# A change to a kernel

A Trainium2 kernel in raw Bass. Each change is traced through the code before it is run; then its result is given, and at the end why.

## The inputs

From the reference program:

~~~python
D_MODEL = 1024
BATCH = 1
SEQ = 512
DEPTH = 1
MIX_WIDTH = D_MODEL
ATTN_WIDTH = MIX_WIDTH // 2
SSM_WIDTH = MIX_WIDTH - ATTN_WIDTH
HEAD_DIM = 64
N_HEADS = ATTN_WIDTH // HEAD_DIM
DILATED_BRANCHES = ((128, 1), (512, 4), (2048, 16))
BLOCK = 128
SSM_GROUP = 16
N_SSM_GROUPS = SSM_WIDTH // SSM_GROUP
STATE_DIM = 64
D_FF = 2816
IN_WIDTH = 3 * ATTN_WIDTH + SSM_WIDTH
NORM_EPS = 1e-6
DT_MIN = 1e-3
DT_MAX = 1e-1
DEPTH_2 = 2
D_MIX = D_MODEL
D_POOL = D_MIX // 2
D_HGRN = D_MIX - D_POOL
POOL_WINDOWS = (2, 4, 8, 16)
N_POOL_GROUPS = len(POOL_WINDOWS)
POOL_GROUP_DIM = D_POOL // N_POOL_GROUPS
HGRN_HEADS = 4
HGRN_HEAD_DIM = D_HGRN // HGRN_HEADS
CHUNK = 64
D_IN = D_POOL + 4 * D_HGRN
D_FF_2 = ((8 * D_MODEL // 3 + 127) // 128) * 128
ALPHA = (2.0 * DEPTH_2) ** 0.25
BETA = (8.0 * DEPTH_2) ** -0.25
LN_EPS = 1e-5
RMS_EPS = 1e-6
_drawn_inputs = setup_inputs
def setup_inputs(seed=0):
    out = dict(first_inputs(seed))
    for name, value in second_inputs(seed + 1).items():
        if name != "x":
            out[name + "_2"] = value
    return out
def setup_inputs(seed=0):
    import zlib
    import numpy as np
    out = dict(_drawn_inputs(seed))
    spreads = {}
    factors = {'a_re': 64.0,
     'b_glu': 8.0,
     'ffn2_post_g': 3.235,
     'pool_scale_2': 8.0,
     'hgrn_norm_g_2': 24.543,
     'b_re': 2.845,
     'b_im': 2.882,
     'c_re': 2.846,
     'c_im': 2.725}
    for name, (base, spread) in spreads.items():
        noise = np.random.default_rng([zlib.crc32(name.encode()), seed]).standard_normal(out[name].shape)
        drawn = base * np.exp(spread * noise) if base else spread * noise
        out[name] = __import__('jax').numpy.asarray(drawn.astype(out[name].dtype))
    for name, factor in factors.items():
        out[name] = (out[name] * factor).astype(out[name].dtype)
    return out
~~~

## The kernel

This version passes the check below. Parts that the changes do not touch are left out, as marked.

~~~python
import math
import concourse.bass as bass
from concourse import mybir
P = 128
T = 512
D = 1024
KD = D // P
NF = 2816 // P
F32 = mybir.dt.float32
F32R = mybir.dt.float32r
U8 = mybir.dt.uint8
ALU = mybir.AluOpType
ACT = mybir.ActivationFunctionType
AX_X = mybir.AxisListType.X
MUL, ADD, SUB = ALU.mult, ALU.add, ALU.subtract
ALPHA = 4.0 ** 0.25
# ... lines 17 to 22 stand in the diff
TURN = 3
LEVELS = (0, 1, 2, 4, 8, 16, 32, 64)
COLS = {}
_at = 0
for _name, _n in (("ident", 128), ("g_f1pre", 8), ("g_f1post", 8), ("g_mpre", 8), ("g_mpost", 8),
                  ("g_f2pre", 8), ("g_f2post", 8), ("ln_g", 48), ("ln_b", 48), ("pool_scale", 8),
                  ("lb", 8), ("hg", 2), ("b_glu", 4), ("a_re", 16), ("a_im", 16), ("log_dt", 16),
# ... lines 30 to 41 left out
for _name, _n in (("f1", FFN_TILES), ("f1 out", OUT_TILES), ("m1", MIX1), ("m1 out", MIX1_OUT), ("f2", FFN_TILES),
# ... lines 43 to 46 left out
                  ("b1", FFN_TILES), ("b1 out", OUT_TILES)):
# ... lines 48 to 50 left out
def stream_plan():
# ... lines 52 to 60 left out
    def rows(name, nk, nn):
# ... lines 62 to 84 left out
    def then_inc(self, *a):
        return self
# ... lines 87 to 90 left out
class Steps:
# ... lines 92 to 98 left out
    def sem(self, name):
        if name not in self.sems:
            self.sems[name] = self.nc.alloc_semaphore(name)
        return self.sems[name]
    def done(self, name, *keys, empties=()):
        n = self.count[name] = self.count.get(name, 0) + 1
        if self.counting:
            for key in keys:
                assert key not in self.value, key
                self.value[key] = (name, n)
            for use in empties:
                self.emptied.setdefault(use, []).append((name, n))
        return self.sem(name), 1
    def at(self, key):
        if self.counting:
            return None, 0
        name, n = self.value[key]
        return self.sem(name), n
    def latest(self, name):
        return self.sem(name), self.count.get(name, 0)
    def empty(self, use):
        if self.counting or use is None:
            return []
        return [(self.sem(name), n) for name, n in self.emptied[use]]
class Banks:
# ... lines 124 to 126 left out
        self.before = {}
        self.held = set()
        self.turn = 0
    def take(self, use, hold=False):
        if use in self.of:
            return
        while self.turn % 8 in self.held:
            self.turn += 1
        i = self.turn % 8
        self.turn += 1
        self.of[use], self.before[use], self.had[i] = i, self.had[i], use
        if hold:
            self.held.add(i)
    def let_go(self, use):
        self.held.discard(self.of[use])
def build(nc, x_d, w_d, cst_d, s5_d, att_d, msk_d, out_d):
    n_units = w_d.shape[0]
    S = Steps(nc)
    B = Banks()
    top = [1152]
    def at(name, shape, dt, offset=None):
        size = math.prod(shape[1:]) * (1 if dt == U8 else 4)
        if offset is None:
            offset = top[0]
            top[0] += (size + 31) // 32 * 32
        return nc.alloc_sbuf_tensor_at(name, list(shape), dt, offset=offset)
# ... lines 153 to 163 left out
    whi = at("whi", [P, NS, 1024], F32R)
    o_w = top[0]
    wraw = at("wraw", [P, NS, 1024], F32)
    wlo = at("wlo", [P, NS, 1024], F32R, o_w)
# ... lines 168 to 177 left out
    Rb = at("Rb", [P, T], F32)
# ... lines 179 to 184 left out
    colf = at("colf", [P, 6, 4], F32)
# ... lines 186 to 205 left out
    Y, _ = ar("Y", [P, KD, T], F32)
# ... lines 207 to 210 left out
    PT, _ = ar("PT", [P, 4, T], F32)
# ... lines 212 to 217 left out
    XS, _ = ar("XS", [P, 64, 2, 16], F32)
# ... lines 219 to 228 left out
    FT, _ = ar("FT", [P, 4, T], F32)
    TT, _ = ar("TT", [P, 4 * T], F32)
# ... lines 231 to 235 left out
    PA, _ = ar("PA", [P, 2, 16 + T], F32)
# ... lines 237 to 240 left out
    def bank(use):
        return bank_t[B.of.get(use, 0)]
    def c(name, i=None, n=1):
        a, b = COLS[name]
        return cst[:, a:b] if i is None else cst[:, a + i:a + i + n]
    ident = c("ident")
    def f32(ap):
        return ap.bitcast(F32)
    landed = [S.sem(f"weights{i}") for i in range(NS)]
# ... lines 250 to 255 stand in the diff
    score = tmp[0:4] + [acc, sq]
    NEXT = {"f1": "m1", "m1": "f2", "f2": "a0", "a0": "h0", "h0": "b0", "b0": "a1", "a1": "h1", "h1": "b1"}
    def tensor_program(pe):
# ... lines 259 to 265 stand in the diff
            h = u % NS
            return whi[:, h, t * P:(t + n) * P], wlo[:, h, t * P:(t + n) * P], ends
        def open_bank(use, hold=False):
            B.take(use, hold) if S.counting else None
            for sem, n in S.empty(B.before[use]):
                pe.wait_ge(sem, n)
            return bank(use)
        def signal(ins, keys):
            if keys:
                ins.then_inc(*S.done("matmul", *keys))
        def mm3(b, sh, sl, mh, ml, start, stop, keys):
            pe.matmul(b, sh, mh, start=start, stop=False)
            pe.matmul(b, sl, mh, start=False, stop=False)
            signal(pe.matmul(b, sh, ml, start=False, stop=stop), keys)
        def gemm_group(use, fresh, keys=(), mid=None, idle=0, moving=(Hh, Hl), keep=False):
            mh, ml = moving
            B.take((use, 0), True), B.take((use, 1), True), B.take((use, 2), True), B.take((use, 3), True)
            bs = [bank((use, i)) for i in range(4)]
            tiles = [None] * 4
            keep_on(open_bank((use, 0)), idle)
            for i in range(4):
                hi, lo, ends = tiles[i] = tile()
                if fresh and i == 0:
                    pe.wait_ge(*S.at(("Hh", fresh, 0)))
                if i:
                    open_bank((use, i))
                pe.matmul(bs[i][:, :], hi, mh[:, 0, :], start=True, stop=False)
                pe.matmul(bs[i][:, :], lo, mh[:, 0, :], start=False, stop=False)
            if fresh:
                pe.wait_ge(*S.at(("Hl", fresh, 0)))
            for i in range(4):
                hi, lo, ends = tiles[i]
# ... lines 298 to 300 left out
            for k in range(1, KD):
                last = k == KD - 1
                if fresh and k < FIRST:
                    pe.wait_ge(*S.at(("Hh", fresh, k)))
                    for i in range(4):
                        hi, lo, ends = tiles[i] = tile()
# ... lines 307 to 309 left out
                    for i in range(4):
                        hi, lo, ends = tiles[i]
                        signal(pe.matmul(bs[i][:, :], hi, ml[:, k, :], start=False, stop=False), ends)
                else:
# ... lines 314 to 316 left out
                    for i in range(4):
                        hi, lo, ends = tile()
# ... lines 319 to 325 left out
        def gemm_tokens(use, toks, fresh, mid, idle=0, moving=(Hh, Hl)):
# ... lines 327 to 330 left out
            for k in range(KD):
                hi, lo, ends = tile(4)
                last = k == KD - 1
# ... lines 334 to 348 left out
        def row(use, nk, mh, ml, hk, lk, fresh, keys=(), mid=None):
            b = open_bank(use, True)
            for k in range(nk):
                hi, lo, ends = tile()
# ... lines 353 to 360 left out
        def half_rows(st, hk, lk, mid=None):
            mh, ml = hi_lo.get(st, (Hh, Hl))
            for nb in range(4):
                b = open_bank((st, "row", nb), True)
                for k in range(4):
                    hi, lo, ends = tile()
# ... lines 367 to 372 left out
        def rest_rows(st, hk, lk, mid=None):
            mh, ml = hi_lo.get(st, (Hh, Hl))
            for nb in range(4):
                b = bank((st, "row", nb))
                for k in range(4, 8):
                    hi, lo, ends = tile()
# ... lines 379 to 391 left out
        def keep_on(b, n):
            for _ in range(n):
                pe.matmul(b[:, :], identr[:, :], identr[:, :].unsqueeze(1).to_broadcast([P, 4, P]), start=True,
                          stop=True, skip_group_check=True)
        def col_sums(src, b, first, keys, perm=False):
# ... lines 397 to 402 left out
        def spread(slot, use, made, idle=0):
            b = open_bank(use)
            keep_on(b, idle)
            pe.wait_ge(*S.at(made))
            for m in range(4):
                ins = pe.matmul(b[:, m * P:(m + 1) * P], colf[:, slot, m:m + 1].to_broadcast([P, P]), ident, start=True,
                                stop=True, skip_group_check=True)
            signal(ins, (("full", use),))
        def rms_cols(tag, perm=False):
            b = open_bank((tag, "cols"))
            for name, src in (("acc", acc), ("sq", sq)):
                pe.wait_ge(*S.at((name, tag)))
                for p_ in range(2 if perm else 1):
                    last = name == "sq" and p_ == (1 if perm else 0)
                    col_sums(src[:, :], b, name == "acc" and not p_, (("full", (tag, "cols")),) if last else (), p_ == 1)
        def rms_mid(st, perm=False):
            def mid(k):
                if k == KD - 2:
                    rms_cols(st, perm)
                if k == KD - 1:
                    spread(0, (st, "rms"), ("spread", st))
# ... lines 424 to 428 left out
        def bank_squares(st, k):
            if 0 < k < KD - 1 and S.counting:
                B.take((st, "square", k))
        def out_rms(st, rows):
            for nb in rows:
                bank_squares(st, nb)
            post_norm(st)
        def post_norm(st):
            rms_cols((st, "post"))
            spread(0, (st, "post rms"), ("spread", (st, "post")), 3)
            B.take((st, "x", 0)), B.take((st, "x", 1))
        def ffn_out_rows(st, mid=None):
# ... lines 441 to 443 left out
                yield nb
        def out_ln(st, nk, rows):
            for nb in rows(ln_mid(st, nk)):
                late = nk == KD
                if nb == 3 + late:
                    for k in range(4 + late):
# ... lines 450 to 456 stand in the diff
            col_sums(sq[:, :], bank((st, "sum zz")), False, (("full", (st, "sum zz")),))
            spread(1, (st, "mean"), ("spread", (st, "mean")))
# ... lines 459 to 464 stand in the diff
                    b = open_bank((st, "centre"))
                    pe.wait_ge(*S.at(("z", st, 1)))
                    col_sums(zsum[:, :], b, True, (("full", (st, "centre")),))
                if (nb, k) == ((3, nk // 2 + 1) if nk > KD else (3, 7)):
                    spread(0, (st, "mu"), ("spread", (st, "mu")))
                if nb == 7 and k == nk - 2:
                    for name, src, ready in (("sum z", zsum, ("z", st, 6)), ("sum zz", acc, ("acc", st))):
                        b = open_bank((st, name), True)
                        pe.wait_ge(*S.at(ready))
                        col_sums(src[:, :], b, True, ())
            return mid
        def mixer_1():
            rms = rms_mid("m1", True)
            gemm_tokens("u", lambda h, k, m: h[:, k, m::4], "m1", rms, 9, (Mh, Ml))
            def turn_u(q):
                b = open_bank(("turn u", q))
                for s in range(4):
                    g = 8 * q + 2 * s
                    ins = pe.transpose(b[:, s * P:(s + 1) * P], U2[:, g:g + 2, :, :], ident)
                signal(ins, (("full", ("turn u", q)),))
# ... lines 485 to 529 left out
            def values(d):
# ... lines 531 to 536 left out
                for sb in range(tb + 1):
                    for e in range(2):
                        h = 2 * hp + e
                        ins = pe.matmul(b[64 * e:64 * e + 64, tb * P:(tb + 1) * P], Vt[:, sb, 64 * h:64 * h + 64],
                                        PT[:, (2 * d + e) % 4, sb * P:(sb + 1) * P], start=tb == 0, stop=sb == tb,
                                        skip_group_check=True)
# ... lines 543 to 600 left out
        def mixer_2(st):
# ... lines 602 to 616 left out
            def level(li):
                for h in range(4):
# ... lines 619 to 627 left out
                    for m in range(4):
                        s = slice(m * P, (m + 1) * P)
                        ins = pe.matmul(b[:, s], KS[:, h, s], QP[:, h, s], start=True, stop=True,
                                        skip_group_check=True)
                    signal(ins, (("full", use),))
            def far(n):
                for h in range(4):
# ... lines 635 to 639 left out
                    for a in range(2):
                        if n == P:
                            s, d = slice(2 * a * P, (2 * a + 1) * P), slice((2 * a + 1) * P, (2 * a + 2) * P)
                            ins = pe.matmul(b[:, a * P:(a + 1) * P], KS[:, h, s], QP[:, h, d], start=True, stop=True,
                                            skip_group_check=True)
# ... lines 645 to 692 left out
            for g in range(4):
                b = open_bank((st, "pool", g))
                hi, lo, ends = tile()
# ... lines 696 to 732 left out
    def scalar_program(act):
        next_hi = [0]
# ... lines 735 to 737 left out
        def hi(u):
            next_hi[0] = u + 1
            act.wait_ge(landed[u % NS], 16 * (u // NS + 1))
            act.activation(whi[:, u % NS, :], wraw[:, u % NS, :], ACT.Copy).then_inc(*S.done("weights_hi", ("hi", u)))
        def table(func):
            act.activation(epsc[:, 3:4], epsc[:, 0:1], func)
        def split_hi(st, k, src, scale=1.0):
# ... lines 745 to 767 left out
        def rms_mid(st, k, n=4):
# ... lines 769 to 785 left out
        def ffn(st, rms, arena_free, side=None, tmp_free=()):
            for j in range(0, NF, 2):
# ... lines 788 to 813 left out
                for i in range(2):
                    act.wait_ge(*S.at(("product", st, j + i)))
                    act.activation(Ah[:, j + i, :], tmp[2 + i][:, :], ACT.Copy).then_inc(
# ... lines 817 to 819 left out
        def square(st, k, src):
            for sem, n in S.empty(B.before.get((st, "square", k))):
                act.wait_ge(sem, n)
            act.activation(bank((st, "square", k))[:, :], src, ACT.Square).then_inc(
                *S.done("squares", ("square", st, k)))
        def out_rms(st, nk, ends, y_free, before):
            for nb in range(KD):
# ... lines 827 to 833 left out
                if nb == KD - 1:
                    table(ACT.Sqrt)
                    act.wait_ge(*S.at(("full", (before, "cols"))))
# ... lines 837 to 840 left out
                act.activation(Y[:, nb, :], row, ACT.Copy).then_inc(
                    *S.done("rows_out", ("Y", st, nb), empties=[(st, "row", nb)]))
                if nb < KD - 1:
                    act.wait_ge(*S.at(("Y", st, nb)))
                if nb == 0:
                    act.wait_ge(*S.at(("full", (before, "cols"))))
                    act.activation(acc[:, :], Y[:, nb, :], ACT.Square).then_inc(
# ... lines 848 to 850 left out
        def post_norm(st, then, g, small_free):
# ... lines 852 to 854 left out
            for k in range(KD):
# ... lines 856 to 862 left out
                if k == 4:
                    hi_to(START[then] + 8)
        def out_ln(st, nk, ends, then, li, acc_free, used):
            late = nk == KD
            for nb in range(KD):
                if nb == 3 + late:
# ... lines 869 to 873 left out
                    act.activation(MUb[:, :], bank((st, "mu"))[:, :], ACT.Copy).then_inc(
                        *S.done("scales", ("mu", st), empties=[(st, "mu")]))
# ... lines 876 to 878 left out
                if nb == 3 + late:
                    act.wait_ge(*S.at(("Y centred", st, 0)))
                    act.wait_ge(*S.at(acc_free))
                    act.activation(acc[:, :], Y[:, 0, :], ACT.Square).then_inc(*S.done("squares", ("acc 0", st)))
                    for k in range(1, 4):
                        act.wait_ge(*S.at(("Y centred", st, k)))
                        square(st, k, Y[:, k, :])
                if nb > 3:
                    act.wait_ge(*S.at(("Y", st, nb)))
                    if nb < KD - 1:
                        square(st, nb, Y[:, nb, :])
                    else:
                        act.activation(sq[:, :], Y[:, nb, :], ACT.Square).then_inc(*S.done("squares", ("sq", st)))
            act.wait_ge(*S.at(("variance", st)))
            act.activation(small[:, 12:16], small[:, 8:12], ACT.Sqrt, bias=epsc[:, 1:2]).then_inc(
                *S.done("roots", ("root", st)))
            if then:
                hi_to(START[then])
                act.wait_ge(*S.at(("H free", st)))
            for k in range(KD):
                lg, lb_ = c("ln_g", li * 8 + k), c("ln_b", li * 8 + k)
                act.wait_ge(*S.at(("normed", st, k)))
                if then:
                    act.activation(Hh[:, k, :], Y[:, k, :], ACT.Identity, scale=lg, bias=lb_).then_inc(
                        *S.done("moving_hi", ("Hh", then, k)))
                act.activation(X[:, k, :], Y[:, k, :], ACT.Identity, scale=lg, bias=lb_).then_inc(
# ... lines 905 to 910 stand in the diff
                return sp5[:, i, :]
            act.activation(S_(0), c("log_dt"), ACT.Exp).then_inc(*S.done("s5_act", "dt"))
            yield
            act.wait_ge(*S.at("dt a"))
            act.activation(S_(3), S_(1), ACT.Exp).then_inc(*S.done("s5_act", "magnitude"))
            yield
            yield
            act.wait_ge(*S.at("angle"))
            act.activation(S_(6), S_(5), ACT.Sin, scale=0.5).then_inc(*S.done("s5_act", "sine"))
            act.activation(S_(7), S_(5), ACT.Sin, scale=-0.5, bias=epsc[:, 2:3]).then_inc(*S.done("s5_act", "cosine"))
# ... lines 921 to 923 left out
            for g2 in range(2):
                for ri, src in enumerate((Bre, Bim)):
                    dst = B2.rearrange("p (a g n) -> p a g n", g=2, n=16)[64 * ri:64 * ri + 64, :, g2, :]
                    act.activation(dst, src[64 * g2:64 * g2 + 64, :, :], ACT.Copy).then_inc(
# ... lines 928 to 931 left out
        def turn_w(q):
            act.wait_ge(*S.at(("full", ("turn w", q))))
            for s in range(2):
                src = bank(("turn w", q))[:, s * 256:(s + 1) * 256].rearrange("p (r g q) -> p g r q", r=2, g=2)
                ins = act.activation(W1[:, 2 * q + s, :, :, :], src, ACT.Copy)
            ins.then_inc(*S.done("s5_act", ("W1 act", q), empties=[("turn w", q)]))
        def mixer_1():
# ... lines 939 to 946 left out
            for m in range(4):
                act.activation(U2[:, :, m, :], bank(("u", m))[:, :].rearrange("p (g n) -> p g n", n=16), ACT.Copy,
                               scale=rcol[:, 4 + m:5 + m]).then_inc(*S.done("s5_act", ("U2", m), empties=[("u", m)]))
            def turn_u(q):
                act.wait_ge(*S.at(("full", ("turn u", q))))
                for e in range(2):
                    src = bank(("turn u", q))[64 * e:64 * e + 64, :].rearrange("p (g j s) -> p g j s", g=4, s=2)
# ... lines 954 to 963 left out
            def lags(q):
                act.wait_ge(*S.at(("full", ("lags", q))))
                act.activation(Kr[:, 4 * q:4 * q + 4, :], bank(("lags", q))[:, :].rearrange("p (s n) -> p s n", s=4),
                               ACT.Copy).then_inc(*S.done("s5_act", ("Kr", q), empties=[("lags", q)]))
            for k in range(KD):
# ... lines 969 to 971 left out
                if k == KD - 1:
                    act.wait_ge(*S.at(("full", "v")))
                    for m in range(4):
                        act.activation(Vt[:, m, :], bank(("v", m))[:, :], ACT.Copy, scale=rcol[:, m:m + 1]).then_inc(
# ... lines 976 to 983 left out
            def attention():
                for d in range(-2, 16):
                    for u in (2 * d + 2, 2 * d + 3):
                        if 0 <= u < len(units):
# ... lines 988 to 991 left out
                            act.activation(s, s, ACT.Copy, scale=rcol[:, o + 2:o + 3]).then_inc(
# ... lines 993 to 1063 left out
        def mixer_2(l, st, arena_free, before):
# ... lines 1065 to 1078 left out
            for h in range(4):
                act.activation(QP[:, h, :], bank(((st, "q"), h))[:, :], ACT.Copy, scale=P ** -0.5).then_inc(
# ... lines 1081 to 1084 left out
            for m in range(4):
                act.activation(V2[:, m, :], bank(((st, "v"), m))[:, :], ACT.Copy).then_inc(
# ... lines 1087 to 1091 left out
            for g in range(4):
                act.activation(U3[:, g, 16:16 + T], bank(((st, "u"), g))[:, :], ACT.Copy).then_inc(
# ... lines 1094 to 1105 left out
            def outputs(h):
                use = (st, "outputs", h)
                act.wait_ge(*S.at(("full", use)))
                act.activation(Oh[:, h, :], bank(use)[:, :], ACT.Copy).then_inc(*S.done("rows_out", ("Oh raw", st, h)))
                act.wait_ge(*S.at(("full", (before, "sum zz") if h < 2 else (st, "head cols", h - 2))))
# ... lines 1111 to 1117 left out
            def pooled_split(g):
# ... lines 1119 to 1121 left out
                act.activation(Ph[:, g, :], tmp[g][:, :], ACT.Copy).then_inc(*S.done("moving_hi", ("Ph", st, g)))
# ... lines 1123 to 1157 left out
                split_hi(so, 4 + h, tmp[h][:, :])
                if h == 1:
                    hi_to(p + 4 + 7)
            hi_to(p + 4 + 15)
            ends = [p + 20 + 4 * (nb + 1) if nb < 4 else p + 36 + KD * (nb - 3) for nb in range(KD)]
            out_ln(so, KD, ends, NEXT[st], 3 * l + 1, ("full", (st, "head cols", 2)), None)
        def row_ends(st):
# ... lines 1165 to 1176 stand in the diff
                hi(2)
        side = s5_small()
        ffn("f1", True, (), side)
        out_rms("f1", NF, row_ends("f1"), ["masks kept"], "f1")
        post_norm("f1", "m1", "g_mpre", ("recip", "f1"))
        mixer_1()
        ffn("f2", True, (("H free", "m1o"),))
        out_rms("f2", NF, row_ends("f2"), [("post a", "m1o")], "f2")
        post_norm("f2", "a0", None, ("recip", "f2"))
        for l in range(2):
            a, h, b = f"a{l}", f"h{l}", f"b{l}"
            ffn(a, False, (("post a", "f2"), ("full", ("f2", "row", 7))) if l == 0 else
                (("X", "b0", 7), ("full", ("b0", "row", 7))), None, ("last product", "b0" if l else "f2"))
# ... lines 1190 to 1194 left out
    def vector_program(dve):
        next_lo = [0]
        slot_of = {}
        def lo_to(tile, late=False):
            while next_lo[0] <= min((tile - 4 if late else tile) // 8 + AHEAD, n_units - 1):
                lo(next_lo[0])
        def lo(u):
            next_lo[0] = u + 1
            if u in pool_lo:
                return
            dve.wait_ge(*S.at(("hi", u)))
            dve.tensor_tensor(wlo[:, u % NS, :], wraw[:, u % NS, :], f32(whi[:, u % NS, :]), SUB).then_inc(
                *S.done("weights_lo", ("lo", u)))
        def split_lo(st, k, src, scale=None, empties=()):
            mh, ml = hi_lo.get(st, (Hh, Hl))
            dve.wait_ge(*S.at(("Hh", st, k)))
            if scale is None:
                ins = dve.tensor_tensor(ml[:, k, :], src, f32(mh[:, k, :]), SUB)
            else:
                ins = dve.scalar_tensor_tensor(ml[:, k, :], src, scale, f32(mh[:, k, :]), MUL, SUB)
# ... lines 1215 to 1220 left out
        def rms_recip(tag, use, n=4):
# ... lines 1222 to 1224 left out
            if n > 4:
                dve.reciprocal(rcol[:, 0:n], small[:, 0:n]).then_inc(*S.done("columns", ("recip", tag)))
        def ffn(st, rms, arena_free, side=None):
            for j in range(0, NF, 2):
# ... lines 1229 to 1238 left out
                if rms:
                    if j == 0:
                        dve.wait_ge(*S.at(("Rb", st)))
                    for i in range(2):
                        if j:
                            dve.wait_ge(*S.at(("product", st, j - 2 + i)))
                        dve.tensor_tensor(tmp[i][:, :], gate[i], Rb[:, :], MUL).then_inc(
# ... lines 1246 to 1256 left out
                for i in range(2):
                    dve.wait_ge(*S.at(("Ah", st, j + i)))
                    dve.tensor_tensor(Al[:, j + i, :], tmp[2 + i][:, :], f32(Ah[:, j + i, :]), SUB).then_inc(
# ... lines 1260 to 1286 left out
        def post_norm(st, then, post_g, pre_g):
            rms_recip((st, "post"), (st, "post rms"))
            dve.wait_ge(*S.at(("full", (st, "post rms"))))
            dve.wait_ge(*S.at(("Y", st, KD - 1)))
            b = bank((st, "post rms"))
            for j in range(2):
                for sem, n in S.empty(B.before.get((st, "x", j))):
                    dve.wait_ge(sem, n)
# ... lines 1295 to 1298 left out
            for k in range(KD):
# ... lines 1300 to 1303 left out
                dve.tensor_tensor(bk[:, :], Y[:, k, :], b[:, :], MUL).then_inc(
# ... lines 1305 to 1317 left out
        def out_ln(st, nk, ends, then, xs, half, y_free, last):
            late = nk == KD
            for nb in range(KD):
# ... lines 1321 to 1342 left out
                dve.scalar_tensor_tensor(Y[:, nb, :], bank((st, "row", nb))[:, :], half, X[:, nb, :], MUL, ADD).then_inc(
                    *S.done("rows", ("Y", st, nb), empties=[(st, "row", nb)]))
                if aside:
                    lo_to(ends[nb] - 1)
                if nb == 3 + late:
                    dve.wait_ge(*S.at(("mu", st)))
                    dve.wait_ge(*S.at(("z", st, 3)))
                    for k in range(4):
                        dve.wait_ge(*S.at(("Y", st, k)))
                        dve.tensor_tensor(Y[:, k, :], Y[:, k, :], MUb[:, :], SUB).then_inc(
                            *S.done("rows", ("Y centred", st, k)))
# ... lines 1354 to 1359 left out
            dve.wait_ge(*S.at(("half col", st)))
            mean = column(1, (st, "mean"))
            dve.scalar_tensor_tensor(mean, z[:, 0:4 * WIDE:WIDE], 1.0 / D, rcol[:, 20:24], MUL, SUB).then_inc(
                *S.done("columns", ("spread", (st, "mean")), empties=[(st, "sum z")]))
            dve.wait_ge(*S.at(("spread", (st, "mean"))))
            dve.tensor_tensor(small[:, 4:8], mean, mean, MUL).then_inc(*S.done("columns", ("mean square", st)))
            dve.wait_ge(*S.at(("full", (st, "sum zz"))))
            dve.wait_ge(*S.at(("mean square", st)))
# ... lines 1368 to 1389 stand in the diff
                    split_lo(then, k - 1, X[:, k - 1, :])
                    if k == 5:
                        lo_to(START[then] + 8)
            if not last:
                dve.wait_ge(*S.at(("X", st, KD - 1)))
                split_lo(then, KD - 1, X[:, KD - 1, :])
        def then_(ins, *keys):
            ins.then_inc(*S.done("s5_dve", *keys))
        def s5_small():
# ... lines 1399 to 1414 left out
            dve.tensor_copy(msk[:, :, :].rearrange("p a b -> p (a b)"),
                            Y[:, 0:2, :].rearrange("p a b -> p (a b)")).then_inc(*S.done("rows", "masks kept"))
# ... lines 1417 to 1510 left out
        def turn_w(q):
            dve.wait_ge(*S.at(("full", ("turn w", q))))
            for s in range(2):
                src = bank(("turn w", q))[:, s * 256:(s + 1) * 256].rearrange("p (r g q) -> p g r q", r=2, g=2)
# ... lines 1515 to 1638 left out
        def mixer_2(l, st):
# ... lines 1640 to 1675 left out
            def level(li):
                if li == 6:
                    decays(7)
                for h in range(4):
# ... lines 1680 to 1683 left out
                    src = bank(use)[:, :].rearrange("p (i t) -> p i t", i=4)
# ... lines 1685 to 1699 left out
                    if h == 0:
                        dve.wait_ge(*S.at("masks kept"))
                    dve.copy_predicated(view, mk, src).then_inc(*S.done("decays", ("Sc", st, li, h), empties=[use]))
                if li != 6:
                    decays(li + 1)
            def pooled(g):
                w = 2 << g
                n = g + 1
                src = PA[:, (n - 1) % 2, :]
                dve.wait_ge(*S.at(("window", st, g)))
                dve.scalar_tensor_tensor(tmp[g][:, :], src[:, 16:16 + T], 1.0 / w, U3[:, g, 16:16 + T], MUL, SUB).then_inc(
                    *S.done("rows", ("pooled body", st, g)))
                dve.tensor_tensor(sq[:, 16 * g:16 * g + 16], src[:, 16:32], c("rcount", 16 * g, 16), MUL).then_inc(
                    *S.done("rows", ("window head", st, g)))
                dve.wait_ge(*S.at(("window head", st, g)))
                dve.tensor_tensor(tmp[g][:, 0:16], sq[:, 16 * g:16 * g + 16], U3[:, g, 16:32], SUB).then_inc(
                    *S.done("rows", ("pooled", st, g)))
            def pooled_split(g):
                dve.wait_ge(*S.at(("Ph", st, g)))
                dve.tensor_tensor(Pl[:, g, :], tmp[g][:, :], f32(Ph[:, g, :]), SUB).then_inc(
# ... lines 1720 to 1778 left out
                if h == 1:
                    lo_to(p + 4 + 7)
            lo_to(p + 4 + 15)
            ends = [p + 20 + 4 * (nb + 1) if nb < 4 else p + 36 + KD * (nb - 3) for nb in range(KD)]
            out_ln(so, KD, ends, NEXT[st], st, 1.0, [], False)
        def row_ends(st):
            return [START[st + " out"] + NF * (nb + 1) for nb in range(KD)]
# ... lines 1786 to 1794 stand in the diff
                lo(2)
            add_before("f1", k - 1)
        side = s5_small()
        ffn("f1", True, (), side)
        out_rms("f1", row_ends("f1"))
        dve.wait_ge(*S.at("half gains"))
        post_norm("f1", "m1", lambda k: gh[:, k:k + 1], "g_mpre")
# ... lines 1802 to 1812 left out
    def gpsimd_program(pool):
        def lo(u):
            if u in pool_lo:
                pool.wait_ge(*S.at(("hi", u)))
                pool.tensor_tensor(wlo[:, u % NS, :], wraw[:, u % NS, :], f32(whi[:, u % NS, :]), SUB).then_inc(
                    *S.done("weights_lo_pool", ("lo", u)))
        def gates(st):
            for j in range(NF):
                pool.wait_ge(*S.at(("silu", st, j)))
                pool.tensor_tensor(tmp[j % 2][:, :], tmp[j % 2][:, :], Rb[:, :], MUL).then_inc(
                    *S.done("pool_gates", ("gate", st, j)))
        def out_ln(st, xs, zsum_free):
            pool.wait_ge(*S.at(("Y", st, 1)))
            pool.wait_ge(*S.at(zsum_free))
            pool.tensor_tensor(zsum[:, :], Y[:, 0, :], Y[:, 1, :], ADD).then_inc(*S.done("pool_sums", ("z", st, 1)))
            for nb in range(2, 7):
                if nb == (3 if st != xs + "o" else 4):
                    pool.wait_ge(*S.at(("mu", st)))
                    pool.wait_ge(*S.at(("X scaled", xs, KD - 1)))
                    for k in range(4, KD):
                        pool.tensor_tensor(X[:, k, :], X[:, k, :], MUb[:, :], SUB).then_inc(
                            *S.done("pool_rows", ("X shifted", st, k)))
                pool.wait_ge(*S.at(("Y", st, nb)))
                pool.wait_ge(*S.at(("full", (st, "centre"))))
                pool.wait_ge(*S.at(("z", st, nb - 1)))
                pool.tensor_tensor(zsum[:, :], zsum[:, :], Y[:, nb, :], ADD).then_inc(*S.done("pool_sums", ("z", st, nb)))
# ... lines 1839 to 1842 left out
        def p(o, a, b, op, key):
            for pr in range(0, 16, 4):
                ins = pool.tensor_tensor(o[:, pr:pr + 4], a[:, pr:pr + 4], b[:, pr:pr + 4], op)
            ins.then_inc(*S.done("s5_pool", key))
            pool.wait_ge(*S.at(key))
        def s5_tables():
# ... lines 1849 to 1865 left out
            for ri, (re, im) in enumerate(((powers(0, 9), powers(1, 9)), (powers(2, 9), powers(0, 9)))):
                for n in range(4):
                    pr = 4 * n
                    ga, gt = Gs[:, n % 2, 0], Gs[:, n % 2, 1]
                    if n or ri:
                        pool.wait_ge(*S.at(("G2 part", ri, n - 1) if n else ("G2 part", ri - 1, 3)))
# ... lines 1872 to 1875 left out
                    for g2 in range(2):
                        r = slice(64 * g2, 64 * g2 + 64)
                        ins = pool.tensor_tensor(G2[64 * ri:64 * ri + 64, 2 * pr + g2:2 * pr + 8:2, :, :], ga[r], gt[r], SUB)
                    ins.then_inc(*S.done("s5_pool", ("G2 part", ri, n), *((("G2", ri),) if n == 3 else ())))
            pool.wait_ge(*S.at(("G2", 1)))
        def mixer_1():
# ... lines 1882 to 1892 left out
            for j in range(63):
# ... lines 1894 to 1898 left out
                pool.wait_ge(*S.at(("state half", j)))
# ... lines 1900 to 1907 left out
        def mixer_2(st, a):
# ... lines 1909 to 1912 left out
            for li in range(2, 10):
# ... lines 1914 to 1926 left out
                pool.tensor_tensor(k4[:, :, 0, :], k4[:, :, 0, :], Tm[:, :, 1:2].to_broadcast([P, nb, m]), MUL).then_inc(
# ... lines 1928 to 1932 left out
            for g in range(4):
                w = 2 << g
                src = U3[:, g, :]
# ... lines 1936 to 1938 left out
                for n in range(g + 1):
# ... lines 1940 to 1942 left out
                    pool.tensor_tensor(dst[:, 16:16 + T], src[:, 16:16 + T], src[:, 16 - d:16 - d + T], ADD).then_inc(
                        *S.done("pool_rows", *keys))
                    pool.wait_ge(*S.at(("window part", st, g, n)))
                    src = dst
# ... lines 1947 to 1952 left out
        lo(START["m1"] // 8 + AHEAD)
        mixer_1()
        lo(START["f2"] // 8 + AHEAD)
        gates("f2")
        lo(START["a0"] // 8 + AHEAD)
        for l in range(2):
            a, h, b = f"a{l}", f"h{l}", f"b{l}"
            out_ln(a, a, ("full", ("b0", "sum z")) if l else ("full", (("f2", "post"), "cols")))
            lo(START[h] // 8 + AHEAD)
            mixer_2(h, a)
            out_ln(h + "o", h, ("full", (h, "head cols", 3)))
            lo(START[b] // 8 + AHEAD)
            out_ln(b, b, ("full", (h + "o", "sum z")))
            if not l:
                lo(START["a1"] // 8 + AHEAD)
    def sync_program(sp):
        def load(u):
            if u >= NS:
                sp.wait_ge(*S.at(("unit", u - NS)))
            sp.dma_start(wraw[:, u % NS, :], w_d[u]).then_inc(landed[u % NS], 16)
        def distances(h):
            sp.dma_start(dist[h % 4][:, :], att_d[:, h, :]).then_inc(dist_in[h % 4], 16)
        def toeplitz(m0, m1):
            for m in range(m0, m1):
# ... lines 1977 to 1986 stand in the diff
                load(2)
        sp.dma_start(MUb[:, :], s5_d[:, 1, :]).then_inc(s5_in, 16)
        sp.dma_start(Y[:, 0:2, :], msk_d).then_inc(msk_in, 16)
        at_m1 = START["m1"] // 8 + NS
        for u in range(3, n_units):
            if u == 9:
                sp.dma_start(tmp[4][:, :], s5_d[:, 0, :]).then_inc(s5_in, 16)
            if u == at_m1 + 6:
                sp.wait_ge(*S.at(("recip", "m1")))
                distances(0)
            if u == at_m1 + 7:
                sp.wait_ge(*S.at(("G2", 1)))
                distances(1)
            if u == at_m1 + 8:
                sp.wait_ge(*S.at(("B2", 3)))
# ... lines 2002 to 2004 left out
            if u == at_m1 + 13:
                sp.wait_ge(*S.at("lags"))
                sp.wait_ge(*S.at("toeplitz zero"))
                toeplitz(0, 1)
            if u == at_m1 + 14:
                sp.wait_ge(*S.at(("score", 6)))
                distances(4)
                sp.wait_ge(*S.at(("score", 7)))
                distances(5)
                toeplitz(1, 8)
            if u == at_m1 + 16:
                sp.wait_ge(*S.at(("score", 14)))
                distances(6)
                sp.wait_ge(*S.at(("score", 15)))
                distances(7)
            load(u)
        for k in range(KD):
            sp.wait_ge(*S.at(("X", "b1", k)))
            sp.dma_start(out_d[:, k, :], X[:, k, :]).then_inc(stored, 16)
        sp.wait_ge(stored, 16 * KD)
# ... lines 2025 to 2027 left out
    S.counting = False
    S.count = {}
# ... lines 2030 to 2063 left out
def kernel(**inputs):
# ... lines 2065 to 2113 left out
    pos = np.arange(16)
# ... lines 2115 to 2130 left out
~~~

## The check

Each version is built for the chip and then run in the instruction-level simulator with its race detector on. The run must end, and the outputs must be finite and agree with the reference within bounds. A version can fail by a data race, a semaphore race, a deadlock, NaN or inf, wrong values, a read of memory that it has not written, or a refusal by the build. The simulator fills memory that was never written with NaN and refuses most reads of bytes that still belong to an earlier tile.

## Change 1, to the kernel above

~~~diff
--- before.py
+++ after.py
@@ -17,6 +17,7 @@
 NS = 4
 AHEAD = 2
 EARLY = 2
+LAST = 5
 HEADS = 8
 WIDE = 64
 FIRST = 4
@@ -250,6 +251,7 @@
     x_in = [S.sem(f"x{i}") for i in range(KD)]
     cst_in, s5_in, msk_in = S.sem("constants"), S.sem("s5"), S.sem("masks")
     dist_in = [S.sem(f"distances{i}") for i in range(4)]
+    first_in = S.sem("first half")
     skip_in, stored = S.sem("toeplitz"), S.sem("stored")
     pool_lo = {START[s] // 8 + AHEAD for s in ("m1", "f2", "a0", "h0", "b0", "a1", "h1", "b1") if START[s] % 8 == 0}
     units = [(2 * hp + e, tb) for hp in range(HEADS // 2) for tb in range(4) for e in range(2)]
@@ -259,7 +261,9 @@
         pos = [0]
         def tile(n=1):
             u, t = divmod(pos[0], 8)
-            if t == 0:
+            if pos[0] == 0:
+                pe.wait_ge(*S.at("first lo"))
+            if pos[0] == 4 or u and t == 0:
                 pe.wait_ge(*S.at(("lo", u)))
             pos[0] += n
             ends = (("unit", u),) if t + n == 8 else ()
@@ -450,7 +454,27 @@
                         bank_squares(st, k)
                 elif nb > 3:
                     bank_squares(st, nb)
-            keep_on(open_bank((st, "mean")), 4)
+            last = st == "b1"
+            if last:
+                for k in range(LAST, KD):
+                    B.take((st, "centred", k), True)
+            def centred(k, part):
+                b = bank((st, "centred", k))
+                if part == 0:
+                    for sem, n in S.empty(B.before[(st, "centred", k)]):
+                        pe.wait_ge(sem, n)
+                    pe.wait_ge(*S.at(("Y", st, k)))
+                    pe.matmul(b[:, :], ident, Y[:, k, :], start=True, stop=False, skip_group_check=True)
+                    return
+                if k == LAST:
+                    pe.wait_ge(*S.at(("negative", st)))
+                for m in range(4):
+                    ins = pe.matmul(b[:, m * P:(m + 1) * P], colf[:, 2, m:m + 1].to_broadcast([P, P]), ident, start=False,
+                                    stop=True, skip_group_check=True)
+                signal(ins, (("centred", st, k),))
+            keep_on(open_bank((st, "mean")), 0 if last else 4)
+            if last:
+                centred(LAST, 0)
             pe.wait_ge(*S.at(("Y", st, 7)))
             col_sums(Y[:, 7, :], bank((st, "sum z")), False, (("full", (st, "sum z")),))
             pe.wait_ge(*S.at(("sq", st)))
@@ -459,6 +483,12 @@
             spread(0, (st, "scale"), ("spread", (st, "scale")))
             B.let_go((st, "sum z"))
             B.let_go((st, "sum zz"))
+            if last:
+                spread(0, (st, "second scale"), ("spread", (st, "scale")))
+                centred(LAST, 1)
+                for k in range(LAST + 1, KD):
+                    centred(k, 0)
+                    centred(k, 1)
         def ln_mid(st, nk):
             def mid(k, nb):
                 if (nb, k) == ((2, nk // 2) if nk > KD else (3, 4)):
@@ -905,6 +935,10 @@
                     *S.done("rows_out", ("X", st, k)))
                 if then and k == 4:
                     hi_to(START[then] + 8)
+                if k == 0 and not then:
+                    act.wait_ge(*S.at(("full", (st, "second scale"))))
+                    act.activation(Rb[:, :], bank((st, "second scale"))[:, :], ACT.Copy).then_inc(
+                        *S.done("scales", ("scale kept", st)))
         def s5_small():
             yield
             def S_(i):
@@ -1165,12 +1199,17 @@
             return [START[st + " out"] + NF * (nb + 1) for nb in range(KD)]
         act.wait_ge(cst_in, 16)
         act.activation(identr[:, :], ident, ACT.Copy).then_inc(*S.done("scales", "identr"))
-        hi(0)
+        act.wait_ge(first_in, 16)
+        act.activation(whi[:, 0, 0:512], wraw[:, 0, 0:512], ACT.Copy).then_inc(*S.done("weights_hi", "first hi"))
         for k in range(KD):
             act.wait_ge(x_in[k], 16)
             pre_norm("f1", "g_f1pre", k, None)
             if k == 0:
                 act.wait_ge(*S.at("eps"))
+                act.wait_ge(landed[0], 16)
+                act.activation(whi[:, 0, 512:1024], wraw[:, 0, 512:1024], ACT.Copy).then_inc(
+                    *S.done("weights_hi", ("hi", 0)))
+                next_hi[0] = 1
             if k == 1:
                 hi(1)
             if k == 4:
@@ -1368,22 +1407,31 @@
             dve.scalar_tensor_tensor(small[:, 8:12], zz[:, 0:4 * WIDE:WIDE], 1.0 / D, small[:, 4:8], MUL, SUB).then_inc(
                 *S.done("columns", ("variance", st), empties=[(st, "sum zz")]))
             b1, b2 = bank((st, "mean")), bank((st, "scale"))
+            if last:
+                dve.tensor_scalar(colf[:, 2, :], mean, -1.0, None, MUL).then_inc(*S.done("columns", ("negative", st)))
             def centred(k):
                 dve.tensor_tensor(Y[:, k, :], Y[:, k, :], b1[:, :], SUB).then_inc(
-                    *S.done("rows", ("mean off", st, k), empties=[(st, "mean")] if k == KD - 1 else []))
+                    *S.done("rows", ("mean off", st, k),
+                            empties=[(st, "mean")] if k == (LAST if last else KD) - 1 else []))
             dve.wait_ge(*S.at(("root", st)))
             dve.reciprocal(column(0, (st, "scale")), small[:, 12:16]).then_inc(
                 *S.done("columns", ("spread", (st, "scale"))))
             dve.wait_ge(*S.at(("full", (st, "mean"))))
             dve.wait_ge(*S.at(("sq", st)))
-            for k in range(EARLY + last):
+            for k in range(LAST if last else EARLY):
                 centred(k)
             dve.wait_ge(*S.at(("full", (st, "scale"))))
             for k in range(KD):
-                if k >= EARLY + last:
+                if k >= EARLY and not last:
                     centred(k)
-                dve.wait_ge(*S.at(("mean off", st, k)))
-                dve.tensor_tensor(Y[:, k, :], Y[:, k, :], b2[:, :], MUL).then_inc(
+                if last and k >= LAST:
+                    dve.wait_ge(*S.at(("centred", st, k)))
+                    dve.wait_ge(*S.at(("scale kept", st)))
+                    src, by = bank((st, "centred", k))[:, :], Rb[:, :]
+                else:
+                    dve.wait_ge(*S.at(("mean off", st, k)))
+                    src, by = Y[:, k, :], b2[:, :]
+                dve.tensor_tensor(Y[:, k, :], src, by, MUL).then_inc(
                     *S.done("rows", ("normed", st, k), empties=[(st, "scale")] if k == KD - 1 else []))
                 if k and not last:
                     dve.wait_ge(*S.at(("X", st, k - 1)))
@@ -1786,9 +1834,16 @@
         dve.wait_ge(cst_in, 16)
         dve.tensor_scalar(gh[:, 0:8], c("g_f1post"), 0.5, None, MUL)
         dve.tensor_scalar(gh[:, 8:16], c("g_f2post"), 0.5, None, MUL).then_inc(*S.done("columns", "half gains"))
-        lo(0)
+        dve.wait_ge(*S.at("first hi"))
+        dve.tensor_tensor(wlo[:, 0, 0:512], wraw[:, 0, 0:512], f32(whi[:, 0, 0:512]), SUB).then_inc(
+            *S.done("weights_lo", "first lo"))
         for k in range(KD):
             split_lo("f1", k, X[:, k, :], c("g_f1pre", k))
+            if k == 0:
+                dve.wait_ge(*S.at(("hi", 0)))
+                dve.tensor_tensor(wlo[:, 0, 512:1024], wraw[:, 0, 512:1024], f32(whi[:, 0, 512:1024]), SUB).then_inc(
+                    *S.done("weights_lo", ("lo", 0)))
+                next_lo[0] = 1
             if k == 1:
                 lo(1)
             if k == 5:
@@ -1977,10 +2032,12 @@
                 for q in range(4):
                     sp.dma_start(W3[16 * m:16 * m + 16, 8 * q:8 * q + 8, 16 * m:P],
                                  Kr[32 * q:32 * q + 16, :, 0:P - 16 * m]).then_inc(skip_in, 16)
-        load(0)
+        sp.dma_start(wraw[:, 0, 0:512], w_d[0, :, 0:512]).then_inc(first_in, 16)
         sp.dma_start(cst[:, :], cst_d).then_inc(cst_in, 16)
         for k in range(KD):
             sp.dma_start(X[:, k, :], x_d[:, k, :]).then_inc(x_in[k], 16)
+            if k == 0:
+                sp.dma_start(wraw[:, 0, 512:1024], w_d[0, :, 512:1024]).then_inc(landed[0], 16)
             if k == 2:
                 load(1)
             if k == 5:
~~~

### Trace

1. Hunks in order.
 - Constant `LAST = 5`.
 - New semaphore `first_in`.
 - `tile()` waits on "first lo" at position 0, on ("lo", 0) at position 4, and on ("lo", u) at t == 0 for u >= 1.
 - Tensor `out_ln`: for b1 only, three held PSUM banks ("centred", 5..7), helper `centred(k, part)`, colf slot 2, and bank "second scale".
 - Scalar `out_ln`: for the last stage, copies "second scale" into `Rb`.
 - Scalar start: `whi` slot 0 is made in two halves.
 - Vector `out_ln`: `negative` goes into colf slot 2; k = 5..7 read PSUM and `Rb`.
 - Vector start: `wlo` slot 0 is made in two halves.
 - Sync start: unit 0 is loaded by two DMAs, on `first_in` and `landed[0]`.

2. Do the split-load counts agree? The first half raises `first_in` to 16, and the second raises `landed[0]` to 16. The scalar side waits for `first_in` 16 before reading columns 0:512 and for `landed[0]` 16 before 512:1024. For u = 4, `hi` waits for 16 * (4 // 4 + 1) = 32, which is the second half plus load(4). load(4) waits for ("unit", 0), raised after tile 7, behind both lo waits. No two DMAs in flight share a semaphore. Closed.

3. Does `wlo` overlay `wraw`? Yes, `wlo` is placed at `o_w`, so the subtraction is in place. The vector engine writes 0:512 after "first hi" and 512:1024 after ("hi", 0). Each scalar read of a half is completed by the increment waited on. The two halves do not overlap, so the scalar read of 512:1024 may run beside the vector write of 0:512.

4. Does the tensor engine read only converted tiles? The first GEMM draws tiles 0..3 for k = 0, columns 0:512, after "first lo". At pos 4 it waits for ("lo", 0), the second `weights_lo` increment of one in-order engine. `pos[0] == 4 or u and t == 0` gives pos 8, 16, ... the old wait. u = 0 with t = 0 occurs only at pos 0. Closed.

5. Can the start deadlock? Scalar: "first hi", pre_norm 0, "eps", `landed[0]`, ("hi", 0). Vector: "first lo", split_lo 0 (needs Hh 0), then ("hi", 0). The producer of "eps" is left out. The vector start, printed in full up to that point, makes no "eps", and the old vector program already needed Hh 1, issued after that wait. Sync issues the second half after x0 with no wait. `next_hi` and `next_lo` become 1 before `hi(1)` and `lo(1)`. No cycle.

6. Which banks does b1 use? Let row 0 take bank a = 0, each row being let go at its end (that line is left out). Row 1 is 1, row 2 is 2, "centre" 3, row 3 is 4, "mu" 5, squares 1..3 are 6, 7, 0. Then row 4 is 1, square 4 is 2, row 5 is 3, square 5 is 4, row 6 is 5, square 6 is 6, row 7 is 7, "sum z" 0 and "sum zz" 1. The new takes follow: centred 5, 6, 7 at banks 2, 3, 4; "mean" 5; "scale" 6. After both `let_go` calls "second scale" gets 7.

7. Does any of these wait on something later? Predecessors are square 4, row 5, square 5, row 6, square 6, row 7. Rows are emptied by the vector Y writes up to Y 7. Who empties the squares is in lines left out, but "mean" formerly followed square 4 by the same count, and that wait was met. "second scale" would deadlock if it followed "scale", emptied only by normed 7. It follows row 7; were row 7 still held, the search would reach bank 0, "sum z", emptied by the vector mean computation. Both are safe.

8. Is the arithmetic right? Part 0 puts ident.T @ Y[:, k, :] = Y over all 512 columns with start=True, so bits over the whole bank are cleared then set. Part 1 adds, for each m, a [P, P] broadcast of colf[:, 2, m] against ident: out[p, j] = colf[j, 2, m]. That is minus the mean of token 128m + j on every partition, the layout `spread` uses. Start is False, so it accumulates. By the Trainium skill's page on PSUM, a later first matmul clears only its own bank; the matmuls between the two parts of k = 5 go to banks 0, 1, 5, 6 and 7. All operands are F32, 512 columns fit one bank.

9. Is Y final when part 0 reads it? Waits on ("Y", st, 5..7) are present. Only k < 4 is recentred by the vector engine; k >= 4 uses X shifted beforehand. Y[5..7] is next overwritten by the vector normed write, after ("centred", st, k), which sits on the last matmul. The Trainium skill's tensor engine page states that matmuls complete in program order, so the Y read is over. The scalar squares are covered by the wait on ("sq", st), and the pool sums by "sum z" full.

10. Is colf slot 2 safe? colf has 6 slots. The write reads `mean` after ("spread", (st, "mean")) was waited for; the reader waits for ("negative", st) at k = 5, and k = 6, 7 follow on the same queue. Earlier users of slot 2, if any, are in lines left out and belong to earlier stages.

11. `Rb`: is the new writer ordered? The scalar engine waits for ("full", "second scale") and writes `Rb`; the vector engine waits for "scale kept". Printed readers of `Rb` are the f1 and f2 gates, whose results feed Y of f2, long consumed. b1 runs its FFN with rms False. Closed by the data chain.

12. Cycle at the tail? Normed 0 needs "mean off" 0 and scale full. Scalar X 0 follows, then "second scale", for which the tensor engine needs only the spread column and row 7 emptied. Vector 5..7 then need "scale kept" and centred 5..7. The tensor engine waits on nothing of normed. No cycle.

13. Legality and bank sharing: the vector multiply takes one PSUM input and `Rb` from SBUF, within the one-PSUM-input rule of the Trainium skill's PSUM page. The vector engine reads banks 5 and 6, then 2..4 after their signals; the scalar engine reads 7 after full; the tensor engine writes banks no one is reading. "mean" is released at k = 4, its last reader for b1; for other stages it stays at KD - 1. `EARLY + last` for other stages was 2, unchanged.

14. Weighing: no fault was found. The riskiest access is the vector overwrite of Y[:, k, :] for k = 5..7 while the tensor engine copies it to PSUM, closed by `dve.wait_ge(*S.at(("centred", st, k)))`. What remains open is unseen reuse of colf slot 2 and the hidden row releases. The forecast is a pass.

Verdict before the run: it passes the check (chance of passing: 86 in 100).

### Result

The version passed the check. It also gave the right result on a Trainium2 chip.

## Why change 1 passed

A near version failed with a data race:

~~~text
PsumBankConflict: PSUM bank conflict (core 0): DVE READ(bank4) and the earlier Activation READ(bank4) both use PSUM bank 4, partitions 0-31, and nothing orders them: the earlier instruction is Activation instruction #1330 and engine DVE is only synchronized with Activation instructions through #1329.
Prior Instruction I-18894 : ACT Activation wait:S[matmul]>=819 out=[dt.float32@Rb_71_set:[[512, 128], [1, 512]]] in=[dt.float32@bank4_set:[[512, 128], [1, 512]], 0, 1, 0] func=ActivationFunctionType.Copy  update:S[scales]++1
[cut]
~~~

From that version to this one:

~~~diff
--- before.py
+++ after.py
@@ -485,4 +485,5 @@
             B.let_go((st, "sum zz"))
             if last:
+                spread(0, (st, "second scale"), ("spread", (st, "scale")))
                 centred(LAST, 1)
                 for k in range(LAST + 1, KD):
@@ -922,8 +923,4 @@
             act.activation(small[:, 12:16], small[:, 8:12], ACT.Sqrt, bias=epsc[:, 1:2]).then_inc(
                 *S.done("roots", ("root", st)))
-            if not then:
-                act.wait_ge(*S.at(("full", (st, "scale"))))
-                act.activation(Rb[:, :], bank((st, "scale"))[:, :], ACT.Copy).then_inc(
-                    *S.done("scales", ("scale kept", st)))
             if then:
                 hi_to(START[then])
@@ -939,4 +936,8 @@
                 if then and k == 4:
                     hi_to(START[then] + 8)
+                if k == 0 and not then:
+                    act.wait_ge(*S.at(("full", (st, "second scale"))))
+                    act.activation(Rb[:, :], bank((st, "second scale"))[:, :], ACT.Copy).then_inc(
+                        *S.done("scales", ("scale kept", st)))
         def s5_small():
             yield
~~~

The easiest place to break was the scale that two engines need at once. The vector engine reads `bank((st, "scale"))` as `b2` for tiles 0 to 4. The scalar engine must make the SBUF copy `Rb` used for tiles 5 to 7.

In the near version, `act.activation(Rb[:, :], bank((st, "scale"))[:, :], ACT.Copy)` read that same bank. Both engines waited for the tensor engine's result, but neither waited for the other. The message shows the Activation read of bank4 into `Rb`, a DVE read of bank4, and DVE synchronized only through #1329, one short of #1330. The DVE instruction is not printed; likely it is the multiply by `b2`.

The rule, from the message and the Trainium skill's PSUM page, is that two engines must not access one bank and quadrant at once, even when both only read.

Here `spread(0, (st, "second scale"), ("spread", (st, "scale")))` builds the same scale in another bank. The scalar engine reads only that bank, after its "full" signal, so no bank is shared. For tiles 5 to 7 the vector engine takes the scale from `Rb`, after `dve.wait_ge(*S.at(("scale kept", st)))`. The passing kernel before the change had no scalar copy of the scale.

The trace in hindsight. The forecast was right. Step 13 decided it: scalar on bank 7, vector on 5 and 6. It stated the separation but did not dwell on read against read, and step 14 named another access, the overwrite of Y[5..7], as the riskiest.
Step 2 is false in "No two DMAs in flight share a semaphore": the eight output stores share `stored`; it holds for the two halves of unit 0.
Step 6 assumed row 0 at bank 0; the message puts "scale" at bank 4 where the step has 6, so its numbers are relative.
Steps 6 and 7 rested on left-out row releases and square readers, step 10 on unseen users of `colf` slot 2. The result settles that none of these breaks this version.

To carry over. When a change makes a second engine read a value in PSUM, check for an order between the two readers or a separate bank for each; waiting for the same producer does not keep two reads apart.
